# Transformer layer combining state-space scan, attention, gated mixing and convolutional feed-forward

A Trainium2 kernel in Tile, and a series of changes to it. Each change is traced through the code, then its result is given.

The kernel runs one layer on 512 latent and 256 context tokens, with features on the partitions. Stages follow in code order: modulation and norms, a state-space branch in pool `ssm`, attention over eight heads in pool `attn`, then gated mixing and a convolutional feed-forward in pool `tail`. Most matrix products go through `mm3`, three products of split float32r operands accumulated in a PSUM bank, which the scalar and vector engines read out. SBUF tiles share a few tags in `sb` (`x8`, `h8`, `c8`, `y8`, `w8`, `g8`), and PSUM has two banks under `"a"`, two under `"b"` and two double banks under `"s"`. Semaphores and slot waits are generated automatically; `in_order` fixes the order of first writes within a tag, and `table` and `act` keep activations behind their table load.

## The inputs

The reference program's inputs, by name, type and shape:

~~~text
x: float32 [1, 512, 1024]
c: float32 [1, 1024]
ctx: float32 [1, 256, 1024]
c_ctx: float32 [1024]
w_mod: float32 [1, 1024, 6144]
b_mod: float32 [1, 6144]
norm1_w: float32 [1, 1024]
norm2_w: float32 [1, 1024]
w_in: float32 [1, 1024, 4096]
q_norm_w: float32 [1, 128]
k_norm_w: float32 [1, 128]
w_attn_br: float32 [1, 1024, 1024]
ssm_lambda_re: float32 [1, 2, 32, 64]
ssm_lambda_im: float32 [1, 2, 32, 64]
ssm_log_dt: float32 [1, 2, 32]
ssm_b_re: float32 [1, 2, 32, 64, 16]
ssm_b_im: float32 [1, 2, 32, 64, 16]
ssm_c_re: float32 [1, 2, 32, 16, 64]
ssm_c_im: float32 [1, 2, 32, 16, 64]
ssm_d: float32 [1, 512]
w_glu: float32 [1, 512, 2048]
w_out: float32 [1, 1024, 1024]
w_up: float32 [1, 1024, 5632]
conv_w: float32 [1, 3, 5632]
conv_b: float32 [1, 5632]
w_down: float32 [1, 2816, 1024]
final_norm_w: float32 [1024]
~~~

## The kernel

This version passes the check below.

~~~python
import math
from contextlib import ExitStack
import concourse.bass as bass
import concourse.tile as tile
from concourse import mybir
from concourse._compat import with_exitstack
from concourse.tile_scheduler import get_on_chip_tiles_written_by_instruction
F32 = mybir.dt.float32
F32R = mybir.dt.float32r
AF = mybir.ActivationFunctionType
OP = mybir.AluOpType
AX = mybir.AxisListType
D = 1024
KT = 8
L = 512
LC = 256
HEADS = 8
KVH = 2
HD = 128
REP = HEADS // KVH
NKEY = LC + L
NJ = 22
EPS = 1e-6
WR = 2
MAGIC = 12582912.0
TWO_PI = 2.0 * math.pi
TWO_PI_LO = 6.283185005187988
PI_LO = 3.1415925025939941
C1 = 6.28125
C2 = 0.0019350051879882812
C3 = TWO_PI - C1 - C2
PV_BMOD, PV_N1, PV_N2, PV_FN = 0, 48, 56, 64
PV_QK, PV_C, PV_CW, PV_CB = 72, 76, 92, 224
PV_N = 268
CS_ID, CS_KA, CS_KB = 0, 128, 128 + 104
CS_N = 128 + 104 + 128
SEC = 208
@with_exitstack
def hybrid_layer_kernel(ctx: ExitStack, tc: tile.TileContext, io, out):
    nc = tc.nc
    V, A, G, T, S = nc.vector, nc.scalar, nc.gpsimd, nc.tensor, nc.sync
    sb = ctx.enter_context(tc.tile_pool(name="sb", bufs=1))
    phase = ExitStack()
    scr = phase.enter_context(tc.tile_pool(name="ssm", bufs=1))
    def tz(shape, tag, bufs=1, dt=F32):
        return tl(shape, tag, bufs, dt, scr)
    pp = ctx.enter_context(tc.tile_pool(name="pp", bufs=1, space=bass.MemoryType.PSUM))
    def tl(shape, tag, bufs=1, dt=F32, pool=None):
        return (pool or sb).tile([128] + list(shape), dt, tag=tag, name=tag, bufs=bufs)
    def t2(n=512):
        return tl([n], "tg", 4)
    SLOTS = {"x8": 2, "h8": 4, "c8": 2, "y8": 1, "w8": 2, "g8": 2}
    def k8(tag, shape, dt=F32):
        return tl(shape, tag, SLOTS[tag], dt)
    def rows(tag, dt=F32R, alloc=k8):
        t = [alloc(tag, [4, 512], dt) for _ in range(2)]
        return [t[i // 4][:, i % 4] for i in range(8)]
    def bank(name="ps", tag="a"):
        return pp.tile([128, 512], F32, tag=tag, name=name, bufs=2)
    acts = {"load": None, "run": []}
    def nosync(ins, prev):
        tc.add_manual_dep(ins, prev.name, mybir.DependencyInfo(mybir.DependencyClass.NoSync, mybir.DependencyReason.DATA),
                          reason="order")
    def table(name):
        i = A.preload_act_table_set(name).ins
        for p in acts["run"]:
            nosync(i, p)
        acts["load"], acts["run"] = i, [i]
    def act(*a, **k):
        i = A.activation(*a, **k).ins
        nosync(i, acts["load"])
        acts["run"].append(i)
    def bank2(name="ps2"):
        return pp.tile([128, 2, 512], F32, tag="s", name=name, bufs=2)
    def f(x):
        return x.bitcast(F32)
    def mm(ps, l, r, start, stop):
        T.matmul(ps, l, r, start=start, stop=stop)
    def mm3(ps, l, r, start, stop):
        mm(ps, l[0], r[0], start, False)
        mm(ps, l[0], r[1], False, False)
        mm(ps, l[1], r[0], False, stop)
    def split(src, hi, lo):
        A.copy(hi, src)
        V.tensor_tensor(lo, src, f(hi), op=OP.subtract)
    def weight(src, shape, tags="w", raw=WR, bufs=2):
        r = tl(shape, tags + "r", raw)
        S.dma_start(r, src)
        h, l = tl(shape, tags + "h", bufs, F32R), tl(shape, tags + "l", bufs, F32R)
        split(r, h, l)
        return h, l
    def ap_of(base, dims, part=None):
        return bass.AP(tensor=base.tensor, offset=base.offset, ap=[base.ap[0]] + dims)
    def in_order():
        seen, last = set(), {}
        for i in list(nc.cur_bb.bb.instructions):
            for t in get_on_chip_tiles_written_by_instruction(i):
                if t.name in seen:
                    continue
                seen.add(t.name)
                p = last.get(t.tag)
                if p is not None and p.name != i.name:
                    nosync(i, p)
                last[t.tag] = i
    pv = tl([PV_N], "pv")
    S.dma_start(pv, io["pv"])
    sp = tl([96], "sp")
    S.dma_start(sp, io["sp"])
    sd = sb.tile([32, 16], F32, tag="sd", name="sd")
    cst = tl([CS_N], "cst")
    S.dma_start(cst, io["cst"])
    S.dma_start(sd, io["sd"])
    ident = cst[:, CS_ID:CS_ID + 128]
    ones = tl([128], "ones")
    G.memset(ones, 1.0)
    cc = tl([8], "cc")
    for i, val in enumerate([EPS, EPS * HD, 0.5 * math.pi]):
        G.memset(cc[:, i:i + 1], val)
    eps, eps_hd, half_pi = cc[:, 0:1], cc[:, 1:2], cc[:, 2:3]
    x = [None] * 8
    for i in range(2):
        xt = k8("x8", [4, L])
        S.dma_start(xt, io["x"][:, 4 * i:4 * i + 4])
        x[4 * i:4 * i + 4] = [xt[:, j] for j in range(4)]
    cx = k8("y8", [KT, LC])
    S.dma_start(cx, io["ctx"])
    table("natural_log_exp_and_others")
    cs = tl([16], "cs")
    cin = pv[:, PV_C:PV_C + 16]
    act(cs, cin, AF.Exp, scale=-1.0)
    V.tensor_scalar(cs, cs, 1.0, None, op0=OP.add)
    V.reciprocal(cs, cs)
    V.tensor_tensor(cs, cs, cin, op=OP.mult)
    def norm_stat(src, n, ps, first, last):
        sq = t2()
        A.activation(sq[:, :n], src, AF.Square)
        mm(ps, ones, sq[:, :n], first, last)
    def rstd_of(ps, n, dst, scale, b):
        act(dst, ps, AF.Ln, scale=scale, bias=b)
        act(dst, dst, AF.Exp, scale=-0.5)
    ps = bank()
    for k in range(KT):
        norm_stat(x[k], L, ps, k == 0, k == KT - 1)
    rs_x = t2()
    rstd_of(ps, L, rs_x, 1.0 / D, eps)
    ps = bank()
    for k in range(KT):
        norm_stat(cx[:, k], LC, ps[:, :LC], k == 0, k == KT - 1)
    rs_c = t2(256)
    rstd_of(ps[:, :LC], LC, rs_c, 1.0 / D, eps)
    sc1b = tl([8], "sc1b")
    V.tensor_scalar(sc1b, pv[:, PV_BMOD + 8:PV_BMOD + 16], 1.0, None, op0=OP.add)
    am = tl([KT, 2], "am")
    shm = tl([KT, 2], "shm")
    hh, hl = rows("h8"), rows("h8")
    ch, cl = k8("c8", [KT, LC], F32R), k8("c8", [KT, LC], F32R)
    ul = [bank2("ul") for _ in range(2)]
    uc = [bank("uc", "b") for _ in range(2)]
    for k in range(KT):
        wm = k8("g8", [KT, 256])
        S.dma_start(wm, io["wmA"][k])
        wh, wl = weight(io["wu"][k], [512])
        ps = bank("mod")
        for v in range(2):
            for j in range(KT):
                mm(ps[:, 2 * v:2 * v + 2], wm[:, j, 128 * v:128 * v + 128], cs[:, 2 * j:2 * j + 2], j == 0, j == KT - 1)
        V.scalar_tensor_tensor(am[:, k], ps[:, 2:4], sc1b[:, k:k + 1],
                               pv[:, PV_N1 + k:PV_N1 + k + 1].to_broadcast([128, 2]), op0=OP.add, op1=OP.mult)
        V.tensor_scalar(shm[:, k], ps[:, 0:2], pv[:, PV_BMOD + k:PV_BMOD + k + 1], None, op0=OP.add)
        for src, rs, n, hi, lo, m in ((x[k], rs_x, L, hh[k], hl[k], 0), (cx[:, k], rs_c, LC, ch[:, k], cl[:, k], 1)):
            t = t2(n)
            V.scalar_tensor_tensor(t, src, am[:, k, m:m + 1], rs, op0=OP.mult, op1=OP.mult)
            A.activation(hi, t, AF.Identity, bias=shm[:, k, m:m + 1])
            V.scalar_tensor_tensor(lo, t, shm[:, k, m:m + 1], f(hi), op0=OP.add, op1=OP.subtract)
        for t in range(4):
            mm3(ul[t // 2][:, t % 2], (hh[k][:, t::4], hl[k][:, t::4]), (wh, wl), k == 0, k == KT - 1)
        for r in range(2):
            sl = slice(128 * r, 128 * r + 128)
            mm3(uc[r], (ch[:, k, sl], cl[:, k, sl]), (wh, wl), k == 0, k == KT - 1)
    u = tl([6, 16, 32], "k12")
    for r in range(2):
        for b in range(4):
            t, cb = 2 * r + b // 2, b % 2
            V.transpose(u[32 * t:32 * t + 32, cb].rearrange("p a b -> p (a b)"), uc[r][32 * b:32 * b + 32])
    for t in range(4):
        for b in range(4):
            V.transpose(u[32 * t:32 * t + 32, 2 + b].rearrange("p a b -> p (a b)"),
                        ul[t // 2][32 * b:32 * b + 32, t % 2])
    def sm(name, n=32):
        return tz([n], "z_" + name)
    def tt(o, a, b, op, eng=V):
        eng.tensor_tensor(o, a, b, op=op)
    lr, li, ld = sp[:, 0:32], sp[:, 32:64], sp[:, 64:96]
    dtt, ldt, mag, rho, ang = sm("dt"), sm("ldt"), sm("mag"), sm("rho"), sm("ang")
    act(dtt, ld, AF.Exp)
    tt(ldt, lr, dtt, OP.mult)
    act(mag, ldt, AF.Exp)
    act(rho, ldt, AF.Exp, scale=4.0)
    tt(ang, li, dtt, OP.mult)
    def wrap(a, r, n):
        V.tensor_scalar(n, a, 1.0 / TWO_PI, MAGIC, op0=OP.mult, op1=OP.add)
        V.tensor_scalar(n, n, MAGIC, None, op0=OP.subtract)
        V.scalar_tensor_tensor(r, n, -C1, a, op0=OP.mult, op1=OP.add)
        V.scalar_tensor_tensor(r, n, -C2, r, op0=OP.mult, op1=OP.add)
        V.scalar_tensor_tensor(r, n, -C3, r, op0=OP.mult, op1=OP.add)
    z1, z2, ang4 = sm("n"), sm("n2"), sm("a4")
    r1, r4 = sm("r1"), sm("r4")
    wrap(ang, r1, z1)
    V.tensor_scalar(r1, r1, PI_LO, -PI_LO, op0=OP.min, op1=OP.max)
    V.tensor_scalar(ang4, ang, 4.0, None, op0=OP.mult)
    wrap(ang4, r4, z2)
    fr, fhi, flo = sm("fr"), sm("fhi"), sm("flo")
    V.tensor_scalar(fr, r4, 1.0 / TWO_PI, None, op0=OP.mult)
    V.tensor_scalar(fhi, fr, 192.0, None, op0=OP.add)
    V.tensor_scalar(fhi, fhi, 192.0, None, op0=OP.subtract)
    tt(flo, fr, fhi, OP.subtract)
    table("silu_and_others")
    sn, co, ab = sm("sn"), sm("co"), sm("ab")
    act(sn, r1, AF.Sin)
    A.activation(ab, r1, AF.Abs)
    act(co, ab, AF.Sin, scale=-1.0, bias=half_pi)
    hs = tz([5, 2, 32], "hs")
    ws = tz([4, 2, 32], "ws")
    tt(hs[:, 1, 0], mag, co, OP.mult)
    tt(hs[:, 1, 1], mag, sn, OP.mult)
    c1, c2 = sm("c1"), sm("c2")
    def cmul(o, a, b):
        tt(c1, a[:, 0], b[:, 0], OP.mult)
        tt(c2, a[:, 1], b[:, 1], OP.mult)
        tt(o[:, 0], c1, c2, OP.subtract)
        tt(c1, a[:, 0], b[:, 1], OP.mult)
        tt(c2, a[:, 1], b[:, 0], OP.mult)
        tt(o[:, 1], c1, c2, OP.add)
    cmul(hs[:, 2], hs[:, 1], hs[:, 1])
    cmul(hs[:, 3], hs[:, 2], hs[:, 1])
    cmul(hs[:, 4], hs[:, 2], hs[:, 2])
    den, nr = sm("den"), sm("nr")
    tt(c1, lr, lr, OP.mult)
    tt(c2, li, li, OP.mult)
    tt(den, c1, c2, OP.add)
    V.reciprocal(den, den)
    V.tensor_scalar(nr, hs[:, 1, 0], 1.0, None, op0=OP.subtract)
    ni = hs[:, 1, 1]
    tt(c1, nr, lr, OP.mult)
    tt(c2, ni, li, OP.mult)
    tt(c1, c1, c2, OP.add)
    tt(ws[:, 0, 0], c1, den, OP.mult)
    tt(c1, ni, lr, OP.mult)
    tt(c2, nr, li, OP.mult)
    tt(c1, c1, c2, OP.subtract)
    tt(ws[:, 0, 1], c1, den, OP.mult)
    for e in range(1, 4):
        cmul(ws[:, e], ws[:, 0], hs[:, e])
    ka = cst[:, CS_KA:CS_KA + 104].rearrange("p (c a) -> p c a", c=8)
    kb = cst[:, CS_KB:CS_KB + 128].rearrange("p (c a) -> p c a", c=8)
    wa, wb = tz([32, 13], "wa"), tz([32, 16], "wb")
    for s in range(4):
        for kk, w, n in ((ka, wa, 13), (kb, wb, 16)):
            fh = fhi[:, 8 * s:8 * s + 8, None].to_broadcast([128, 8, n])
            fl = flo[:, 8 * s:8 * s + 8, None].to_broadcast([128, 8, n])
            o = w[:, 8 * s:8 * s + 8]
            ta, tq = tz([8, n], "pw1"), tz([8, n], "pw2")
            tt(ta, kk, fh, OP.mult, G)
            V.tensor_scalar(tq, ta, MAGIC, None, op0=OP.add)
            V.tensor_scalar(tq, tq, MAGIC, None, op0=OP.subtract)
            tt(ta, ta, tq, OP.subtract, G)
            tt(tq, kk, fl, OP.mult, G)
            tt(o, ta, tq, OP.add, G)
    wpad, hpad = k8("w8", [2, 2, 4, 128]), k8("w8", [2, 2, 4, 128])
    G.memset(wpad, 0.0)
    G.memset(hpad, 0.0)
    y = k8("y8", [4, 512])
    for s in range(4):
        cols = slice(8 * s, 8 * s + 8)
        bb, cb_, cp = tz([2, 8, 16], "bb"), tz([2, 8, 16], "cb"), tz([2, 8, 32], "cp")
        S.dma_start(bb, io["sb"][s])
        S.dma_start(cb_, io["sc"][s])
        S.dma_start(cp, io["scp"][s])
        def padded(src, scal, pad, slot):
            sre = scal[:, 0, cols]
            sim = scal[:, 1, cols]
            p1, p2 = tz([2, 8, 16], "pw1"), tz([2, 8, 16], "pw2")
            for p, sc_ in ((p1, sre), (p2, sim)):
                tt(p, src, sc_[:, None, :, None].to_broadcast([128, 2, 8, 16]), OP.mult, G)
            s0, s1 = slot
            for g in range(2):
                pa = slice(64 * g, 64 * g + 64)
                for ri in range(2):
                    b0 = pad[pa, ri, 0, 0, s0 * 32 + g * 16:]
                    o = ap_of(b0, [[512 + (s1 - s0) * 32, 2], [128, 4], [1, 16]])
                    a_, b_ = p1[pa, ri], p2[pa, 1 - ri]
                    tt(o, a_.rearrange("p (d k) q -> p d k q", d=2), b_.rearrange("p (d k) q -> p d k q", d=2),
                       OP.add if ri else OP.subtract)
        for e in range(4):
            padded(bb, ws[:, e], wpad, (3 - e, e))
        for e in range(1, 5):
            padded(cb_, hs[:, e], hpad, (e - 1, 4 - e))
        cn = tz([8, 32], "cn")
        V.tensor_scalar(cn, cp[:, 1], -1.0, None, op0=OP.mult)
        kps = bank("kps", "b")
        for d in range(2):
            for k in range(4):
                o = kps[:, (d * 4 + k) * 32:(d * 4 + k) * 32 + 32]
                mm(o, wpad[:, 0, d, k], cp[:, 0, d * 4 + k], True, False)
                mm(o, wpad[:, 1, d, k], cn[:, d * 4 + k], False, True)
        kv_ = kps[:, 0:256].rearrange("p (d k q) -> p d k q", d=2, k=4)
        tp = tz([4, 4, 32], "tp", 2)
        d0, d1 = (scr.tile([32, 4, 32], F32, tag=n, name=n) for n in ("d0", "d1"))
        tt(d0, cst[0:32, None, 0:32].to_broadcast([32, 4, 32]),
           sd[:, 4 * s:4 * s + 4, None].to_broadcast([32, 4, 32]), OP.mult, G)
        A.copy(d1, kv_[96:128, 0])
        tt(d0, d0, d1, OP.add)
        tt(d0, d0, kv_[0:32, 1], OP.add)
        for t in range(4):
            V.tensor_copy(tp[32 * t:32 * t + 32, :, t], d0)
        for tau in range(1, 4):
            for t in range(4 - tau):
                A.copy(tp[32 * t:32 * t + 32, :, t + tau], kv_[32 * (3 - tau):32 * (3 - tau) + 32, 0])
            for t in range(tau, 4):
                V.tensor_copy(tp[32 * t:32 * t + 32, :, t - tau], kv_[32 * tau:32 * tau + 32, 1])
        yps = bank("yps", "b")
        for k in range(4):
            pair = 4 * s + k
            cp2 = slice(8 * s + k, 8 * s + 8, 4)
            wv, wq = tz([2, 13, 16], "wv"), tz([2, SEC], "wq")
            tt(wv, wa[:, cp2, :, None].to_broadcast([128, 2, 13, 16]),
               wb[:, cp2, None, :].to_broadcast([128, 2, 13, 16]), OP.add, G)
            wv = wv.rearrange("p c a b -> p c (a b)")
            V.tensor_scalar(wq, wv, MAGIC, None, op0=OP.add)
            V.tensor_scalar(wq, wq, MAGIC, None, op0=OP.subtract)
            tt(wv, wv, wq, OP.subtract)
            A.activation(wq, wv, AF.Abs)
            tab = tz([2, 420], "tab", 2)
            tv = tab[:, :, 0:2 * SEC].rearrange("p c (d n) -> p c d n", d=2)
            act(tv[:, 0], wq, AF.Sin, scale=-TWO_PI_LO, bias=half_pi)
            act(tv[:, 1], wv, AF.Sin, scale=TWO_PI_LO)
            tout = tab.rearrange("p c (d n) -> p c d n", d=2)
            gps = bank("gps", "b")
            for d in range(2):
                for ri in range(2):
                    i = 2 * d + ri
                    T.transpose(gps[:, 128 * i:128 * i + 128], wpad[:, ri, d, k], ident)
            gt = tz([4, 128], "gt", 2)
            A.copy(gt, gps.rearrange("p (i n) -> p i n", i=4))
            gp = bank2("gp")
            for d in range(2):
                for ri in range(2):
                    i = 2 * d + ri
                    mm(gp[:, d, 192 * ri:192 * ri + 192], gt[:, i], u[:, :, pair], True, True)
            gv = gp[:, :, 0:384].rearrange("p d (r n) -> p d r n", r=2)
            p1, p2 = tz([2, 2, 192], "p", 2), tz([2, 2, 192], "p", 2)
            cosb = tv[:, 0, :, None, 0:192].to_broadcast([128, 2, 2, 192])
            sinb = tv[:, 1, :, None, 0:192].to_broadcast([128, 2, 2, 192])
            tt(p1, gv, cosb, OP.mult)
            tt(p2, gv, sinb, OP.mult)
            tt(p1[:, :, 0], p1[:, :, 0], p2[:, :, 1], OP.add)
            tt(p1[:, :, 1], p2[:, :, 0], p1[:, :, 1], OP.subtract)
            st = tz([2, 2, 256], "st", 2)
            for ri in range(2):
                c0 = 8 * s + k
                V.tensor_tensor_scan(st[:, 0, ri, 0:192], rho[:, c0:c0 + 1].to_broadcast([128, 192]), p1[:, 0, ri], 0.0,
                                     op0=OP.mult, op1=OP.add)
                c0 += 4
                V.tensor_tensor_scan(st[:, 1, ri, 253:189:-1], rho[:, c0:c0 + 1].to_broadcast([128, 64]),
                                     p1[:, 1, ri, 63::-1], 0.0, op0=OP.mult, op1=OP.add)
                V.tensor_tensor_scan(st[:, 1, ri, 189:61:-1], rho[:, c0:c0 + 1].to_broadcast([128, 128]),
                                     p1[:, 1, ri, 191:63:-1], st[:, 1, ri, 190:191], op0=OP.mult, op1=OP.add)
            q1, q2 = (tz([2, 2, 128], "ts", 3) for _ in range(2))
            sv = st[:, :, :, 63:191]
            tt(q1, sv, tout[:, 0, :, None, 63:191].to_broadcast([128, 2, 2, 128]), OP.mult, G)
            tt(q2, sv, tout[:, 1, :, None, 63:191].to_broadcast([128, 2, 2, 128]), OP.mult, G)
            tt(q1[:, :, 0], q1[:, :, 0], q2[:, :, 1], OP.add, G)
            tt(q1[:, :, 1], q1[:, :, 1], q2[:, :, 0], OP.subtract, G)
            o = yps[:, 128 * k:128 * k + 128]
            mm(o, tp[:, k], u[:, 2:6, pair], True, False)
            for d in range(2):
                for ri in range(2):
                    mm(o, hpad[:, ri, d, k], q1[:, d, ri], False, d + ri == 2)
        for t in range(4):
            A.copy(y[32 * s:32 * s + 32, :, t::4], yps[32 * t:32 * t + 32].rearrange("p (k c) -> p k c", k=4))
    def proj(src, i):
        w = weight(src[i], [KT, 128])
        ps = bank("proj")
        for k in range(KT):
            mm3(ps, (w[0][:, k], w[1][:, k]), (hh[k], hl[k]), k == 0, k == KT - 1)
        return ps
    ms = rows("x8", F32)
    for i in range(8):
        act(ms[i], proj(io["wgs"], i), AF.Tanh, scale=0.5)
    phase.close()
    phase = ExitStack()
    scr = phase.enter_context(tc.tile_pool(name="attn", bufs=1))
    rc, rsn = tz([512], "P", 6), tz([512], "P", 6)
    S.dma_start(rc, io["rope"][0])
    S.dma_start(rsn, io["rope"][1])
    qct, qst = tz([512], "qct"), tz([512], "qst")
    kct, kst = tz([512], "P", 6), tz([512], "P", 6)
    for i, t_, r_ in ((0, qct, rc), (1, qst, rsn), (2, kct, rc), (3, kst, rsn)):
        V.tensor_scalar(t_, r_, pv[:, PV_QK + i:PV_QK + i + 1], None, op0=OP.mult)
    def rope(ps, ct, st_, o):
        t1 = tz([512], "tq", 3)
        V.tensor_tensor(o, ps, ct, op=OP.mult)
        V.tensor_tensor(t1[0:64], ps[64:128], st_[0:64], op=OP.mult)
        V.tensor_tensor(t1[64:128], ps[0:64], st_[64:128], op=OP.mult)
        G.tensor_tensor(o, o, t1, op=OP.add)
    kk = tl([2, KVH, NKEY], "k12", 1, F32R)
    table("natural_log_exp_and_others")
    kh, kl = kk[:, 0], kk[:, 1]
    for g in range(KVH):
        w = weight(io["wk"][g], [KT, 128])
        for n, off in ((LC, 0), (L, LC)):
            ps = bank("kp")[:, :n]
            for k in range(KT):
                mm3(ps, (w[0][:, k], w[1][:, k]), (hh[k], hl[k]) if off else (ch[:, k], cl[:, k]), k == 0, k == KT - 1)
            ss = bank("kss", "b")[:, :n]
            norm_stat(ps, n, ss, True, True)
            rs = t2(n)
            rstd_of(ss, n, rs, 1.0 / HD, eps)
            kr = t2(n)
            if off:
                rope(ps, kct, kst, kr)
                G.tensor_tensor(kr, kr, rs, op=OP.mult)
            else:
                V.scalar_tensor_tensor(kr, ps, pv[:, PV_QK + 2:PV_QK + 3], rs, op0=OP.mult, op1=OP.mult)
            split(kr, kh[:, g, off:off + n], kl[:, g, off:off + n])
    wv_ = [weight(io["wv"][i], [4, 256]) for i in range(2)]
    vh, vl = k8("w8", [6, 256], F32R), k8("w8", [6, 256], F32R)
    for j in range(6):
        ps = bank("vp")[:, :256]
        for k in range(KT):
            if j < 2:
                st_ = (ch[:, k, 128 * j:128 * j + 128], cl[:, k, 128 * j:128 * j + 128])
            else:
                st_ = (hh[k][:, 128 * j - 256:128 * j - 128], hl[k][:, 128 * j - 256:128 * j - 128])
            w = wv_[k // 4]
            mm3(ps, st_, (w[0][:, k % 4], w[1][:, k % 4]), k == 0, k == KT - 1)
        split(ps, vh[:, j], vl[:, j])
    yh, yl = k8("c8", [4, 512], F32R), k8("c8", [4, 512], F32R)
    table("gelu_apprx_tanh_and_others")
    act(y, y, AF.Gelu_apprx_tanh)
    split(y, yh, yl)
    for i in range(8):
        w = weight(io["wglu"][i], [4, 256])
        pa, pb = bank("ga"), bank("gb", "b")
        for p, o in ((pa, 0), (pb, 128)):
            for k in range(4):
                mm3(p, (w[0][:, k, o:o + 128], w[1][:, k, o:o + 128]), (yh[:, k], yl[:, k]), k == 0, k == 3)
        tb = t2()
        act(tb, pb, AF.Tanh, scale=0.5)
        V.scalar_tensor_tensor(tb, tb, 1.0, pa, op0=OP.add, op1=OP.mult)
        V.scalar_tensor_tensor(ms[i], ms[i], 1.0, tb, op0=OP.add, op1=OP.mult)
    table("natural_log_exp_and_others")
    def query(h):
        ps = proj(io["wq"], h)
        sq = tz([512], "tq", 3)
        A.activation(sq, ps, AF.Square)
        qr = tz([512], "tq", 3)
        rope(ps, qct, qst, qr)
        qh, ql = tz([512], "qh", 2, F32R), tz([512], "ql", 2, F32R)
        split(qr, qh, ql)
        ssp = bank("qss", "b")
        for b in range(4):
            mm(ssp[:, b:b + 1], sq[:, 128 * b:128 * b + 128], ones[:, 0:1], True, True)
        rq = tz([4], "rq", 2)
        rstd_of(ssp[:, 0:4], 4, rq, 1.0, eps_hd)
        return qh, ql, rq
    ah, al = [], []
    nxt = query(0)
    for h in range(HEADS):
        g = h // REP
        if h % 4 == 0:
            for o in (ah, al):
                t = k8("g8" if h < 4 else "c8", [4, 512], F32R)
                o += [t[:, i] for i in range(4)]
        qh, ql, rq = nxt
        if h + 1 < HEADS:
            nxt = query(h + 1)
        P = [tz([NKEY], "P", 6) for _ in range(4)]
        sm_, nb = tz([4], "sum", 2), tz([4], "nb", 2)
        for b in range(4):
            sc_ = bank2("sc")
            qs = (qh[:, 128 * b:128 * b + 128], ql[:, 128 * b:128 * b + 128])
            mm3(sc_[:, 0], qs, (kh[:, g, 0:512], kl[:, g, 0:512]), True, True)
            mm3(sc_[:, 1, 0:256], qs, (kh[:, g, 512:768], kl[:, g, 512:768]), True, True)
            sv = sc_.rearrange("p a b -> p (a b)")[:, 0:NKEY]
            V.tensor_reduce(nb[:, b:b + 1], sv, axis=AX.X, op=OP.max)
            V.scalar_tensor_tensor(nb[:, b:b + 1], nb[:, b:b + 1], -1.0, rq[:, b:b + 1], op0=OP.mult, op1=OP.mult)
            act(P[b], sv, AF.Exp, scale=rq[:, b:b + 1], bias=nb[:, b:b + 1], accum_out=sm_[:, b:b + 1])
            V.reciprocal(sm_[:, b:b + 1], sm_[:, b:b + 1])
            V.tensor_scalar(P[b], P[b], sm_[:, b:b + 1], None, op0=OP.mult)
        po = bank("po", "b")
        for j in range(6):
            tps = bank("tps")
            for b in range(4):
                T.transpose(tps[:, 128 * b:128 * b + 128], P[b][:, 128 * j:128 * j + 128], ident)
            pth, ptl = tz([512], "pth", 3, F32R), tz([512], "ptl", 3, F32R)
            split(tps, pth, ptl)
            vs = slice(128 * g, 128 * g + 128)
            mm3(po, (vh[:, j, vs], vl[:, j, vs]), (pth, ptl), j == 0, j == 5)
        split(po, ah[h], al[h])
    phase.close()
    scr = ctx.enter_context(tc.tile_pool(name="tail", bufs=1))
    mods = tl([4, KT], "mods")
    def more_mods(i):
        v, half = divmod(i, 2)
        c0 = 512 * half
        acc = tz([512], "acc")
        for k in range(KT):
            wm = tz([512], "wmB", 2)
            S.dma_start(wm, io["wmB"][v, half, k])
            if k == 0:
                V.tensor_scalar(acc, wm, cs[:, 0:1], None, op0=OP.mult)
            else:
                V.scalar_tensor_tensor(acc, wm, cs[:, 2 * k:2 * k + 1], acc, op0=OP.mult, op1=OP.add)
        ps = bank("mod2", "b")
        for i in range(4):
            mm(ps[:, i:i + 1], acc[:, 128 * i:128 * i + 128], ones[:, 0:1], True, True)
        o = 16 + 8 * v + 4 * half
        V.tensor_tensor(mods[:, v, 4 * half:4 * half + 4], ps[:, 0:4], pv[:, PV_BMOD + o:PV_BMOD + o + 4], op=OP.add)
    g1, sh2, sc2, g2 = (mods[:, v] for v in range(4))
    t8 = lambda tag, shape, dt: tz(shape, tag, 4, dt)
    mh, ml = rows("t8", alloc=t8), rows("t8", alloc=t8)
    table("silu_and_others")
    for i in range(8):
        ps = proj(io["wga"], i)
        tg = t2()
        act(tg, ps, AF.Tanh, scale=0.5)
        w = weight(io["wab"][i], [KT, 128])
        ps = bank("pab")
        for k in range(KT):
            mm3(ps, (w[0][:, k], w[1][:, k]), (ah[k], al[k]), k == 0, k == KT - 1)
        V.scalar_tensor_tensor(tg, tg, 1.0, ps, op0=OP.add, op1=OP.mult)
        V.scalar_tensor_tensor(tg, tg, 2.0, ms[i], op0=OP.mult, op1=OP.add)
        split(tg, mh[i], ml[i])
        more_mods(i)
    g1q, a2 = tl([KT], "g1q"), tl([KT], "a2")
    V.tensor_scalar(g1q, g1, 0.25, None, op0=OP.mult)
    V.scalar_tensor_tensor(a2, sc2, 1.0, pv[:, PV_N2:PV_N2 + 8], op0=OP.add, op1=OP.mult)
    x1 = []
    for i in range(2):
        xt = k8("x8", [4, L])
        S.dma_start(xt, io["x"][:, 4 * i:4 * i + 4])
        x1 += [xt[:, j] for j in range(4)]
    sps = bank("n2", "b")
    for i in range(8):
        w = weight(io["wo"][i], [KT, 128])
        ps = bank("po2")
        for k in range(KT):
            mm3(ps, (w[0][:, k], w[1][:, k]), (mh[k], ml[k]), k == 0, k == KT - 1)
        V.scalar_tensor_tensor(x1[i], ps, g1q[:, i:i + 1], x1[i], op0=OP.mult, op1=OP.add)
        norm_stat(x1[i], L, sps, i == 0, i == 7)
    rs2 = t2()
    table("natural_log_exp_and_others")
    rstd_of(sps, L, rs2, 1.0 / D, eps)
    fh, fl = rows("h8"), rows("h8")
    for k in range(KT):
        t = t2()
        V.scalar_tensor_tensor(t, x1[k], a2[:, k:k + 1], rs2, op0=OP.mult, op1=OP.mult)
        A.activation(fh[k], t, AF.Identity, bias=sh2[:, k:k + 1])
        V.scalar_tensor_tensor(fl[k], t, sh2[:, k:k + 1], f(fh[k]), op0=OP.add, op1=OP.subtract)
    table("silu_and_others")
    acth, actl = [], []
    for n in range(5):
        for o in (acth, actl):
            t = k8(("g8", "c8", "w8")[n], [4, 512], F32R) if n < 3 else t8("t8", [4, 512], F32R)
            o += [t[:, i] for i in range(4)]
    t = tl([4, 512], "k12", 1, F32R)
    acth += [t[:, 0], t[:, 1]]
    actl += [t[:, 2], t[:, 3]]
    for j in range(NJ):
        zs = []
        for half in range(2):
            w = weight(io["wup"][j, half], [KT, 128])
            ps = bank("up")
            for k in range(KT):
                mm3(ps, (w[0][:, k], w[1][:, k]), (fh[k], fl[k]), k == 0, k == KT - 1)
            i = half * NJ + j
            cw = [pv[:, PV_CW + 44 * t + i:PV_CW + 44 * t + i + 1] for t in range(3)]
            z = tz([512], "zc", 4)
            A.activation(z, ps, AF.Identity, scale=cw[1], bias=pv[:, PV_CB + i:PV_CB + i + 1])
            V.scalar_tensor_tensor(z[:, 1:512], ps[:, 0:511], cw[0], z[:, 1:512], op0=OP.mult, op1=OP.add)
            V.scalar_tensor_tensor(z[:, 0:511], ps[:, 1:512], cw[2], z[:, 0:511], op0=OP.mult, op1=OP.add)
            zs.append(z)
        sg = t2()
        act(sg, zs[1], AF.Silu)
        G.tensor_tensor(sg, sg, zs[0], op=OP.mult)
        split(sg, acth[j], actl[j])
    fps = bank("fn", "b")
    for i in range(8):
        ps = bank("down")
        for q in range(3):
            n = (8, 8, 6)[q]
            w = weight(io["wdn"][i][:, 8 * q:8 * q + n], [n, 128])
            for k in range(n):
                j = 8 * q + k
                mm3(ps, (w[0][:, k], w[1][:, k]), (acth[j], actl[j]), j == 0, j == NJ - 1)
        V.scalar_tensor_tensor(x1[i], ps, g2[:, i:i + 1], x1[i], op0=OP.mult, op1=OP.add)
        norm_stat(x1[i], L, fps, i == 0, i == 7)
    rsf = t2()
    table("natural_log_exp_and_others")
    rstd_of(fps, L, rsf, 1.0 / D, eps)
    for i in range(8):
        o = t2()
        V.scalar_tensor_tensor(o, x1[i], pv[:, PV_FN + i:PV_FN + i + 1], rsf, op0=OP.mult, op1=OP.mult)
        S.dma_start(out[:, i], o)
    in_order()
def _layout(i):
    import numpy as np
    def cols(a):
        return a.reshape(-1, 128).T
    a = {k: np.asarray(v) for k, v in i.items()}
    dt = a["x"].dtype
    io = {}
    io["x"] = a["x"][0].T.reshape(8, 128, L).transpose(1, 0, 2)
    io["ctx"] = a["ctx"][0].reshape(64, 4, D).transpose(2, 1, 0).reshape(8, 128, LC).transpose(1, 0, 2)
    perm = np.concatenate([np.arange(0, HD, 2), np.arange(1, HD, 2)])
    swap = np.roll(perm, 64)
    qn, kn = a["q_norm_w"][0], a["k_norm_w"][0]
    cond = np.stack([cols(a["c"][0]), cols(a["c_ctx"])], 2).reshape(128, 16)
    io["pv"] = np.concatenate([
        cols(a["b_mod"][0]), cols(a["norm1_w"][0]), cols(a["norm2_w"][0]), cols(a["final_norm_w"]),
        np.stack([qn[perm], qn[swap], kn[perm], kn[swap]], 1), cond,
        np.concatenate([cols(a["conv_w"][0, t]) for t in range(3)], 1), cols(a["conv_b"][0])], 1)
    def pairs(v):
        v = v.reshape(2, 4, 4, 2, 64, *v.shape[3:])
        r = tuple(range(5, v.ndim))
        return v.transpose(3, 4, 1, 0, 2, *r).reshape(128, 32, *v.shape[5:])
    full = lambda v: np.broadcast_to(v[:, :, None], (2, 32, 64))
    io["sp"] = np.concatenate([pairs(a["ssm_lambda_re"][0]), pairs(a["ssm_lambda_im"][0]),
                               pairs(full(a["ssm_log_dt"][0]))], 1)
    bl = lambda re, im: np.stack([re, im], 1).reshape(128, 2, 4, 8, -1).transpose(2, 0, 1, 3, 4)
    io["sb"] = bl(pairs(a["ssm_b_re"][0]), pairs(a["ssm_b_im"][0]))
    cre, cim = (pairs(a[n][0].transpose(0, 1, 3, 2)) for n in ("ssm_c_re", "ssm_c_im"))
    io["sc"] = bl(cre, cim)
    def pad(v):
        o = np.zeros((128, 32, 2, 16), dt)
        o[:64, :, 0], o[64:, :, 1] = v[:64], v[64:]
        return o.reshape(128, 32, 32)
    io["scp"] = bl(pad(cre), pad(cim))
    io["sd"] = a["ssm_d"][0].reshape(16, 32).T
    fwd_a, bwd_a = list(range(13)), [3, 2, 1, 0, 11, 10, 9, 8, 7, 6, 5, 4, 3]
    ka = np.array([fwd_a] * 4 + [bwd_a] * 4, dt) * 16
    kb = np.array([list(range(16))] * 4 + [list(range(15, -1, -1))] * 4, dt)
    io["cst"] = np.concatenate([np.eye(128, dtype=dt), np.broadcast_to(ka.reshape(1, -1), (128, 104)),
                                np.broadcast_to(kb.reshape(1, -1), (128, 128))], 1)
    rows, colp = np.divmod(np.arange(L), 64)
    inv = (np.float32(10000.0) ** (-np.arange(0, 64, 2, dtype=np.float32) / np.float32(64))).astype(np.float32)
    an = np.concatenate([rows.astype(np.float32)[None] * inv[:, None], colp.astype(np.float32)[None] * inv[:, None]], 0)
    c_, s_ = np.cos(an), np.sin(an)
    io["rope"] = np.stack([np.concatenate([c_, c_], 0), np.concatenate([-s_, s_], 0)]).astype(dt)
    wm = a["w_mod"][0].reshape(8, 128, 6, 8, 128)
    io["wmA"] = wm[:, :, 0:2].transpose(3, 1, 0, 2, 4).reshape(8, 128, 8, 256)
    io["wmB"] = wm[:, :, 2:].reshape(8, 128, 4, 2, 512).transpose(2, 3, 0, 1, 4)
    w = a["w_in"][0]
    q, k, v, u, gs = w[:, :1024], w[:, 1024:1280], w[:, 1280:1536], w[:, 1536:2048], w[:, 2048:]
    def tiles(m, n=128):
        return m.reshape(m.shape[0] // 128, 128, m.shape[1] // n, n).transpose(2, 1, 0, 3)
    io["wq"] = tiles(q.reshape(D, HEADS, HD)[:, :, perm].reshape(D, -1))
    io["wk"] = tiles(k.reshape(D, KVH, HD)[:, :, perm].reshape(D, -1))
    io["wv"] = v.reshape(2, 4, 128, 256).transpose(0, 2, 1, 3)
    io["wu"] = u.reshape(8, 128, 512)
    io["wga"], io["wgs"] = tiles(gs[:, :D]), tiles(gs[:, D:])
    io["wab"], io["wo"] = tiles(a["w_attn_br"][0]), tiles(a["w_out"][0])
    wg = a["w_glu"][0].reshape(4, 4, 32, 2, 8, 128)
    io["wglu"] = wg.transpose(4, 0, 2, 1, 3, 5).reshape(8, 128, 4, 256)
    io["wup"] = tiles(a["w_up"][0]).reshape(2, NJ, 128, 8, 128).transpose(1, 0, 2, 3, 4)
    io["wdn"] = tiles(a["w_down"][0])
    return {k: np.ascontiguousarray(v) for k, v in io.items()}
def kernel(**inputs):
    import numpy as np
    import concourse.bacc as _bacc
    from concourse.bass_utils import run_bass_kernel_spmd as _run
    arrays = _layout(inputs)
    nc = _bacc.Bacc("TRN2", target_bir_lowering=False, num_devices=1)
    io = {n: nc.dram_tensor(n, v.shape, mybir.dt.from_np(v.dtype), kind="ExternalInput").ap() for n, v in arrays.items()}
    out = nc.dram_tensor("out", (128, KT, L), F32, kind="ExternalOutput").ap()
    with tile.TileContext(nc, schedule_with_timeline_sim=True) as tc:
        hybrid_layer_kernel(tc, io, out)
    r = _run(nc, [arrays], core_ids=[0])
    got = np.asarray(r.results[0]["out"])
    return np.ascontiguousarray(got.transpose(1, 0, 2).reshape(D, L).T)[None]
~~~

## The check

Each version is built for the chip and then run in the instruction-level simulator with its race detector on. The run must end, and the outputs must be finite and agree with the reference within bounds. A version can fail by a data race (a PSUM bank conflict among them), a semaphore race, a deadlock, NaN or inf, wrong values, a read of memory that it has not written, or a refusal by the build. The simulator fills memory that was never written with NaN and refuses most reads of bytes that still belong to an earlier tile. Tile gives a tile its slot at its first write; tiles of one tag take their slots in the order in which the code first writes them, while other ready work may be reordered; a deadlock over slots is found when the kernel is built.

## Change 1, to the kernel above

~~~diff
--- before.py
+++ after.py
@@ -378,23 +378,26 @@
                     mm(o, hpad[:, ri, d, k], q1[:, d, ri], False, d + ri == 2)
         for t in range(4):
             A.copy(y[32 * s:32 * s + 32, :, t::4], yps[32 * t:32 * t + 32].rearrange("p (k c) -> p k c", k=4))
-    def proj(src, i):
+    def proj(src, i, tag="a"):
         w = weight(src[i], [KT, 128])
-        ps = bank("proj")
+        ps = bank("proj", tag)
         for k in range(KT):
             mm3(ps, (w[0][:, k], w[1][:, k]), (hh[k], hl[k]), k == 0, k == KT - 1)
         return ps
     ms = rows("x8", F32)
     for i in range(8):
         act(ms[i], proj(io["wgs"], i), AF.Tanh, scale=0.5)
+    ga = rows("g8", F32)
+    for i in range(8):
+        act(ga[i], proj(io["wga"], i), AF.Tanh, scale=0.5)
     phase.close()
     phase = ExitStack()
     scr = phase.enter_context(tc.tile_pool(name="attn", bufs=1))
-    rc, rsn = tz([512], "P", 6), tz([512], "P", 6)
+    rc, rsn = tz([512], "P", 5), tz([512], "P", 5)
     S.dma_start(rc, io["rope"][0])
     S.dma_start(rsn, io["rope"][1])
     qct, qst = tz([512], "qct"), tz([512], "qst")
-    kct, kst = tz([512], "P", 6), tz([512], "P", 6)
+    kct, kst = tz([512], "P", 5), tz([512], "P", 5)
     for i, t_, r_ in ((0, qct, rc), (1, qst, rsn), (2, kct, rc), (3, kst, rsn)):
         V.tensor_scalar(t_, r_, pv[:, PV_QK + i:PV_QK + i + 1], None, op0=OP.mult)
     def rope(ps, ct, st_, o):
@@ -435,6 +438,23 @@
             w = wv_[k // 4]
             mm3(ps, st_, (w[0][:, k % 4], w[1][:, k % 4]), k == 0, k == KT - 1)
         split(ps, vh[:, j], vl[:, j])
+    mods = tl([4, KT], "mods")
+    def more_mods(i, tag, bufs):
+        v, half = divmod(i, 2)
+        c0 = 512 * half
+        acc = tz([512], tag, bufs)
+        for k in range(KT):
+            wm = tz([512], tag, bufs)
+            S.dma_start(wm, io["wmB"][v, half, k])
+            if k == 0:
+                V.tensor_scalar(acc, wm, cs[:, 0:1], None, op0=OP.mult)
+            else:
+                V.scalar_tensor_tensor(acc, wm, cs[:, 2 * k:2 * k + 1], acc, op0=OP.mult, op1=OP.add)
+        ps = bank("mod2", "b")
+        for i in range(4):
+            mm(ps[:, i:i + 1], acc[:, 128 * i:128 * i + 128], ones[:, 0:1], True, True)
+        o = 16 + 8 * v + 4 * half
+        V.tensor_tensor(mods[:, v, 4 * half:4 * half + 4], ps[:, 0:4], pv[:, PV_BMOD + o:PV_BMOD + o + 4], op=OP.add)
     yh, yl = k8("c8", [4, 512], F32R), k8("c8", [4, 512], F32R)
     table("gelu_apprx_tanh_and_others")
     act(y, y, AF.Gelu_apprx_tanh)
@@ -449,9 +469,11 @@
         act(tb, pb, AF.Tanh, scale=0.5)
         V.scalar_tensor_tensor(tb, tb, 1.0, pa, op0=OP.add, op1=OP.mult)
         V.scalar_tensor_tensor(ms[i], ms[i], 1.0, tb, op0=OP.add, op1=OP.mult)
+        if i < 5:
+            more_mods(i, "P", 5)
     table("natural_log_exp_and_others")
     def query(h):
-        ps = proj(io["wq"], h)
+        ps = proj(io["wq"], h, "b")
         sq = tz([512], "tq", 3)
         A.activation(sq, ps, AF.Square)
         qr = tz([512], "tq", 3)
@@ -469,13 +491,13 @@
     for h in range(HEADS):
         g = h // REP
         if h % 4 == 0:
-            for o in (ah, al):
-                t = k8("g8" if h < 4 else "c8", [4, 512], F32R)
+            for o, t in zip((ah, al), ("c8", "c8") if h < 4 else ("y8", "al8")):
+                t = (tz if t == "al8" else tl)([4, 512], t, SLOTS.get(t, 1), F32R)
                 o += [t[:, i] for i in range(4)]
         qh, ql, rq = nxt
         if h + 1 < HEADS:
             nxt = query(h + 1)
-        P = [tz([NKEY], "P", 6) for _ in range(4)]
+        P = [tz([NKEY], "P", 5) for _ in range(4)]
         sm_, nb = tz([4], "sum", 2), tz([4], "nb", 2)
         for b in range(4):
             sc_ = bank2("sc")
@@ -498,44 +520,24 @@
             vs = slice(128 * g, 128 * g + 128)
             mm3(po, (vh[:, j, vs], vl[:, j, vs]), (pth, ptl), j == 0, j == 5)
         split(po, ah[h], al[h])
-    phase.close()
-    scr = ctx.enter_context(tc.tile_pool(name="tail", bufs=1))
-    mods = tl([4, KT], "mods")
-    def more_mods(i):
-        v, half = divmod(i, 2)
-        c0 = 512 * half
-        acc = tz([512], "acc")
-        for k in range(KT):
-            wm = tz([512], "wmB", 2)
-            S.dma_start(wm, io["wmB"][v, half, k])
-            if k == 0:
-                V.tensor_scalar(acc, wm, cs[:, 0:1], None, op0=OP.mult)
-            else:
-                V.scalar_tensor_tensor(acc, wm, cs[:, 2 * k:2 * k + 1], acc, op0=OP.mult, op1=OP.add)
-        ps = bank("mod2", "b")
-        for i in range(4):
-            mm(ps[:, i:i + 1], acc[:, 128 * i:128 * i + 128], ones[:, 0:1], True, True)
-        o = 16 + 8 * v + 4 * half
-        V.tensor_tensor(mods[:, v, 4 * half:4 * half + 4], ps[:, 0:4], pv[:, PV_BMOD + o:PV_BMOD + o + 4], op=OP.add)
     g1, sh2, sc2, g2 = (mods[:, v] for v in range(4))
-    t8 = lambda tag, shape, dt: tz(shape, tag, 4, dt)
-    mh, ml = rows("t8", alloc=t8), rows("t8", alloc=t8)
-    table("silu_and_others")
+    mh, ml = rows("h8"), rows("h8")
     for i in range(8):
-        ps = proj(io["wga"], i)
         tg = t2()
-        act(tg, ps, AF.Tanh, scale=0.5)
         w = weight(io["wab"][i], [KT, 128])
         ps = bank("pab")
         for k in range(KT):
             mm3(ps, (w[0][:, k], w[1][:, k]), (ah[k], al[k]), k == 0, k == KT - 1)
-        V.scalar_tensor_tensor(tg, tg, 1.0, ps, op0=OP.add, op1=OP.mult)
+        V.scalar_tensor_tensor(tg, ga[i], 1.0, ps, op0=OP.add, op1=OP.mult)
         V.scalar_tensor_tensor(tg, tg, 2.0, ms[i], op0=OP.mult, op1=OP.add)
         split(tg, mh[i], ml[i])
-        more_mods(i)
+        if i < 3:
+            more_mods(5 + i, "P", 5)
     g1q, a2 = tl([KT], "g1q"), tl([KT], "a2")
     V.tensor_scalar(g1q, g1, 0.25, None, op0=OP.mult)
     V.scalar_tensor_tensor(a2, sc2, 1.0, pv[:, PV_N2:PV_N2 + 8], op0=OP.add, op1=OP.mult)
+    phase.close()
+    scr = ctx.enter_context(tc.tile_pool(name="tail", bufs=1))
     x1 = []
     for i in range(2):
         xt = k8("x8", [4, L])
@@ -552,7 +554,8 @@
     rs2 = t2()
     table("natural_log_exp_and_others")
     rstd_of(sps, L, rs2, 1.0 / D, eps)
-    fh, fl = rows("h8"), rows("h8")
+    t8 = lambda tag, shape, dt: tz(shape, tag, 4, dt)
+    fh, fl = rows("t8", alloc=t8), rows("t8", alloc=t8)
     for k in range(KT):
         t = t2()
         V.scalar_tensor_tensor(t, x1[k], a2[:, k:k + 1], rs2, op0=OP.mult, op1=OP.mult)
@@ -562,7 +565,7 @@
     acth, actl = [], []
     for n in range(5):
         for o in (acth, actl):
-            t = k8(("g8", "c8", "w8")[n], [4, 512], F32R) if n < 3 else t8("t8", [4, 512], F32R)
+            t = k8(("w8", "c8", "g8", "h8", "h8")[n], [4, 512], F32R)
             o += [t[:, i] for i in range(4)]
     t = tl([4, 512], "k12", 1, F32R)
     acth += [t[:, 0], t[:, 1]]
~~~

The change computes the `wga` gates early into `ga`, spreads `more_mods` over the GLU loop and the `wab` loop, and reassigns several SBUF and PSUM tags. Two things are to be checked: whether `acc` can hold one of five `"P"` slots while the `wm` tiles pass through the others, and whether every earlier tenant of `c8`, `y8`, `g8` and `h8` is last read before its slot's new tile is written.

Each `more_mods` call writes nine tiles of `"P"`: eight `wm` by DMA, and `acc`, first written at k = 0. Each `wm` is read by one vector step; `acc` is read by the later steps and four `mm` calls. So `acc` holds one slot and the `wm` tiles pass through four, each waiting only for reads that stand earlier in code order. The rope tables before need four slots, a head needs four, and every request says 5.

On `c8`, `ch` and `cl` end with the `vp` matmuls, `yh` and `yl` with the GLU matmuls, then `ah` and `al` of heads 0 to 3 follow. On `y8`, `y` ends at `split(y, yh, yl)`, before head 4. On `g8`, the modulation weights end in their own loop, and `ga` ends in the `wab` loop, before the `wup` loop. On `h8`, `hh` and `hl` end in `query(7)`, called at h = 6, before `mh`; `mh` and `ml` end in the `wo` loop. `al8` is read before `phase.close()`, and with it `attn` takes just over 53 KiB beside the 152 KiB of `sb`, within the roughly 208 KiB per partition. Under `"b"`, `proj` and `ssp` are read out inside `query` and `po` by its `split`, each before the tile two places later in that tag is written. Every wait points to an earlier line, so no circle forms and no live tile is overwritten.

Verdict: it passes the check.

Result: the version passed the check.

## Change 2, on top of change 1

~~~diff
--- before.py
+++ after.py
@@ -480,7 +480,7 @@
         rope(ps, qct, qst, qr)
         qh, ql = tz([512], "qh", 2, F32R), tz([512], "ql", 2, F32R)
         split(qr, qh, ql)
-        ssp = bank("qss", "b")
+        ssp = bank("qss")
         for b in range(4):
             mm(ssp[:, b:b + 1], sq[:, 128 * b:128 * b + 128], ones[:, 0:1], True, True)
         rq = tz([4], "rq", 2)
@@ -520,8 +520,11 @@
             vs = slice(128 * g, 128 * g + 128)
             mm3(po, (vh[:, j, vs], vl[:, j, vs]), (pth, ptl), j == 0, j == 5)
         split(po, ah[h], al[h])
+    phase.close()
+    scr = ctx.enter_context(tc.tile_pool(name="tail", bufs=1))
     g1, sh2, sc2, g2 = (mods[:, v] for v in range(4))
-    mh, ml = rows("h8"), rows("h8")
+    t8 = lambda tag, shape, dt: tz(shape, tag, 4, dt)
+    mh, ml = rows("t8", alloc=t8), rows("t8", alloc=t8)
     for i in range(8):
         tg = t2()
         w = weight(io["wab"][i], [KT, 128])
@@ -532,12 +535,10 @@
         V.scalar_tensor_tensor(tg, tg, 2.0, ms[i], op0=OP.mult, op1=OP.add)
         split(tg, mh[i], ml[i])
         if i < 3:
-            more_mods(5 + i, "P", 5)
+            more_mods(5 + i, "wmB", 4)
     g1q, a2 = tl([KT], "g1q"), tl([KT], "a2")
     V.tensor_scalar(g1q, g1, 0.25, None, op0=OP.mult)
     V.scalar_tensor_tensor(a2, sc2, 1.0, pv[:, PV_N2:PV_N2 + 8], op0=OP.add, op1=OP.mult)
-    phase.close()
-    scr = ctx.enter_context(tc.tile_pool(name="tail", bufs=1))
     x1 = []
     for i in range(2):
         xt = k8("x8", [4, L])
@@ -554,8 +555,7 @@
     rs2 = t2()
     table("natural_log_exp_and_others")
     rstd_of(sps, L, rs2, 1.0 / D, eps)
-    t8 = lambda tag, shape, dt: tz(shape, tag, 4, dt)
-    fh, fl = rows("t8", alloc=t8), rows("t8", alloc=t8)
+    fh, fl = rows("h8"), rows("h8")
     for k in range(KT):
         t = t2()
         V.scalar_tensor_tensor(t, x1[k], a2[:, k:k + 1], rs2, op0=OP.mult, op1=OP.mult)
@@ -565,7 +565,7 @@
     acth, actl = [], []
     for n in range(5):
         for o in (acth, actl):
-            t = k8(("w8", "c8", "g8", "h8", "h8")[n], [4, 512], F32R)
+            t = k8(("g8", "c8", "w8")[n], [4, 512], F32R) if n < 3 else t8("t8", [4, 512], F32R)
             o += [t[:, i] for i in range(4)]
     t = tl([4, 512], "k12", 1, F32R)
     acth += [t[:, 0], t[:, 1]]
~~~

The change moves `ssp` to bank tag `"a"`, closes pool `attn` before the `wab` loop, and exchanges tags among `mh`, `ml`, `fh`, `fl` and the `acth`/`actl` tiles. Two things are to be checked: whether four `wmB` slots fit in `tail` and let `acc` persist while `wm` tiles rotate, and whether every tile the `wab` loop reads, `al8` included, still owns its bytes there.

`tail` holds `t8`, four slots of 8 KiB, and `wmB` and `zc`, four of 2 KiB each: 48 KiB. `sb` takes 152 KiB of the roughly 208 KiB that the Trainium skill's page "SBUF — State Buffer" leaves, so `tail` fits once `attn` is gone. `acc` keeps one `wmB` slot and the `wm` tiles rotate through three.

`al[4:8]` lie in `al8`, requested from `attn` at h = 4. The `wab` matmuls read them in every iteration, last at i = 7, after `phase.close()`. `attn` is 53 KiB, so `tail` lies over its bytes and gives out no tile until `al8` is released.

At i = 0 `split(tg, mh[i], ml[i])` needs a `t8` slot and waits. The `tg` tiles of i = 0 to 3, unread by their splits, hold all four `"tg"` slots, so `tg` of i = 4 cannot be written. The `pab` tiles of i = 4 and 5 keep both `"a"` banks, so i = 6 gets none and i = 7 stands behind it. The last read of `al8` never runs, `al8` is never released, and the circle closes.

Verdict: it deadlocks.

Result: the version deadlocked.

~~~text
DeadlockException: Deadlock detected!
Tile x8_5148 (needed by I-5149, InstDMACopy from kernel.py::545) is waiting for a slot of tag 'x8' (without tag= or offset=, a tile's tag is its name) of pool 'sb' (bufs=2); all of that tag's slots are held by x8_1983, x8_5146.
Tile tg_4998 (needed by I-5030, InstTensorScalarPtr from kernel.py::534) is waiting for a slot of tag 'tg' (without tag= or offset=, a tile's tag is its name) of pool 'sb' (bufs=4); all of that tag's slots are held by tg_4761, tg_4828, tg_4895, tg_4962.
Tile pab_5077 (needed by I-5078, InstMatmult from kernel.py::78) is waiting for a slot of tag 'a' of pool 'pp' (bufs=2); all of that tag's slots are held by pab_5005, pab_5041.
[cut]
~~~

## Change 3, on top of change 1

~~~diff
--- before.py
+++ after.py
@@ -480,7 +480,7 @@
         rope(ps, qct, qst, qr)
         qh, ql = tz([512], "qh", 2, F32R), tz([512], "ql", 2, F32R)
         split(qr, qh, ql)
-        ssp = bank("qss", "b")
+        ssp = bank("qss")
         for b in range(4):
             mm(ssp[:, b:b + 1], sq[:, 128 * b:128 * b + 128], ones[:, 0:1], True, True)
         rq = tz([4], "rq", 2)
~~~

The change moves the `ssp` tile in `query` from bank tag `"b"` to the default tag `"a"`. Two things are to be checked: whether the two banks of `"a"` serve `ssp` and the `tps` tiles in written order without a circular wait, and whether the two banks of `"b"`, now alternating between `proj` and `po`, are each released before the next tile of that tag needs them.

In iteration h, tag `"a"` is first written by `ssp` of `query(h + 1)` and then by six `tps` tiles, j = 0 to 5. Four `mm` calls write `ssp`, and the `Ln` step of `rstd_of` reads it into `rq`. `rq` has two slots, and the one needed was last read by the exponentials of head h - 1. Those precede that head's transposes, whose `tps` tiles come before this `ssp` in the order of `"a"`. Each `tps` is freed by its own `split`. In code order one tile of `"a"` is alive at a time, against two banks, and every wait is for an earlier line.

Tag `"b"` takes `proj` of `query(h + 1)`, then `po` of head h, then the next `proj`. `proj` is read by the `Square` step and three products in `rope`, all inside `query`. `po` accumulates over six j and is read by `split(po, ah[h], al[h])`. Each bank's reads stand before the line that writes the bank's next tile, so both tags release in written order and no circle forms.

Verdict: it passes the check.

Result: the version passed the check.

## Change 4, on top of change 3

~~~diff
--- before.py
+++ after.py
@@ -520,8 +520,11 @@
             vs = slice(128 * g, 128 * g + 128)
             mm3(po, (vh[:, j, vs], vl[:, j, vs]), (pth, ptl), j == 0, j == 5)
         split(po, ah[h], al[h])
+    phase.close()
+    scr = ctx.enter_context(tc.tile_pool(name="tail", bufs=1))
     g1, sh2, sc2, g2 = (mods[:, v] for v in range(4))
-    mh, ml = rows("h8"), rows("h8")
+    t8 = lambda tag, shape, dt: tz(shape, tag, 4, dt)
+    mh, ml = rows("t8", alloc=t8), rows("t8", alloc=t8)
     for i in range(8):
         tg = t2()
         w = weight(io["wab"][i], [KT, 128])
~~~

The change closes pool `attn` and opens a pool `tail` before the `wab` loop, placing `mh` and `ml` there under `t8`; the later close and `tail` pool remain. Two things are to be checked: whether the two `tail` pools, each with four `t8` slots, fit in SBUF together, and whether the `al8` tile behind `al` still owns its bytes when the `wab` loop reads it.

The first `tail` is entered on `ctx`, so it stays open to the end of the kernel. It holds `mh` and `ml` under `t8`, four slots of 8 KiB, and, because `scr` now names it, the five 2 KiB slots of `more_mods(5 + i, "P", 5)`: 42 KiB. After `a2` the second `phase.close()` finds an empty stack, and another `tail` opens with `t8` for `fh` and `fl`, 32 KiB, and `zc`, 8 KiB: 40 KiB. The tags of `sb` come to 152 KiB. The Trainium skill's page "SBUF — State Buffer" leaves about 208 KiB per partition, and 152 + 42 + 40 = 234, so the second `tail` has no room.

`al[4:8]` lie in `al8` of `attn`, closed before the `wab` loop that reads them up to i = 7. `mh` at i = 0 needs `tail` bytes lying over `attn`, so it waits for a release that stands behind it: a second fault, a circular wait. Scheduling happens on leaving the context, after the kernel function has placed its pools, so the missing room is met first.

Verdict: the build refuses it.

Result: the version was refused by the build.

~~~text
ValueError: Not enough space for pool "tail" with 40 kb per partition, max_allocated=0 in MemoryType.SB. There was 14 kb per partition left
  Pool allocated at kernel.py:543
  line 684, in kernel: hybrid_layer_kernel(tc, io, out)
~~~

## Change 5, on top of change 3

~~~diff
--- before.py
+++ after.py
@@ -532,7 +532,7 @@
         V.scalar_tensor_tensor(tg, tg, 2.0, ms[i], op0=OP.mult, op1=OP.add)
         split(tg, mh[i], ml[i])
         if i < 3:
-            more_mods(5 + i, "P", 5)
+            more_mods(5 + i, "wmB", 4)
     g1q, a2 = tl([KT], "g1q"), tl([KT], "a2")
     V.tensor_scalar(g1q, g1, 0.25, None, op0=OP.mult)
     V.scalar_tensor_tensor(a2, sc2, 1.0, pv[:, PV_N2:PV_N2 + 8], op0=OP.add, op1=OP.mult)
~~~

The change gives the last three `more_mods` calls a tag `"wmB"` with four slots in place of tag `"P"` with five. Two things are to be checked: whether pool `attn`, still open there, has SBUF room for four `wmB` slots beside its other tags, and whether `acc` keeps its `wmB` slot through all eight steps while the `wm` tiles rotate through the remaining slots.

`more_mods` requests its tiles through `tz`, and `scr` is still `attn` in the `wab` loop, because `phase.close()` stands after `a2`. The tags of `attn` are `"P"`, five slots of 3 KiB; `qct` and `qst`, 4 KiB; `"tq"`, 6; `qh` and `ql`, 8; `pth` and `ptl`, 12; `al8`, 8. With the small `rq`, `sum` and `nb` that is just over 53 KiB, and four `wmB` slots of 2 KiB raise it past 61.

`sb` holds `x8` 16, `h8` 32, `c8` 16, `y8` 8, `w8` 16, `g8` 16, `k12` 12, the weight tags 24 and `tg` 8, 148 KiB, and nearly 4 of small tiles. The Trainium skill's page "SBUF — State Buffer" leaves about 208 KiB per partition. 152 + 61 = 213, so `attn` cannot be placed beside `sb`.

At the second place each call writes `acc` and eight `wm` tiles. `acc` would keep one slot and the `wm` tiles would pass through three, each freed by its vector step. That place holds, but the pool does not fit and the build stops.

Verdict: the build refuses it.

Result: the version was refused by the build.

~~~text
ValueError: Not enough space for pool "attn" with 61.1875 kb per partition, max_allocated=0 in MemoryType.SB. There was 56 kb per partition left
  Pool allocated at kernel.py:395
  line 681, in kernel: hybrid_layer_kernel(tc, io, out)
~~~
